# Transformer block: HGRN and retention mixing, SwiGLU feed-forward, two layer norms

A Trainium2 kernel in Tile, and a series of changes to it. Each change is traced through the code, then its result is given.

The kernel processes 1024 prompt tokens and 32 sample tokens (eight sequences of four) as 1056 columns of `X`, which holds each value as a high and a low part so that `group` forms a product from three matmuls per K tile. In the first part the projections run on TensorE while `mixer` generators, queued in `side` and advanced by `tick`, compute scores, states and outputs head by head. In the second part `oproj`, `gu` and `down` work on the three column chunks of `CHB`, and `norm` and `center` generators are interleaved in the same way. PSUM is split into three `pj` banks and five `mx` banks. Tracked accesses to tiles and slot releases order the engines; there are no hand-written semaphores.

## The inputs

The reference program's inputs, by name, type and shape:

~~~text
x_prompt: float32 [1, 1024, 1024]
x_sample: float32 [8, 4, 1024]
state_hgrn: float32 [1, 8, 4, 128, 128]
state_ret: float32 [1, 8, 4, 128, 128]
w_in: float32 [1, 1024, 4096]
lb_logits: float32 [2, 512]
hgrn_norm_g: float32 [1, 4, 128]
ret_norm_g: float32 [1, 4, 128]
w_out: float32 [1, 1024, 1024]
ln1_g: float32 [1, 1024]
ln1_b: float32 [1, 1024]
w_gate: float32 [1, 1024, 2816]
w_up: float32 [1, 1024, 2816]
w_down: float32 [1, 2816, 1024]
ln2_g: float32 [1, 1024]
ln2_b: float32 [1, 1024]
~~~

## The kernel

This version passes the check below.

~~~python
from collections import deque
from contextlib import ExitStack
import numpy as np
import concourse.bass as bass
import concourse.tile as tile
from concourse import mybir
F32 = mybir.dt.float32
F32R = mybir.dt.float32r
I32 = mybir.dt.int32
U8 = mybir.dt.uint8
AF = mybir.ActivationFunctionType
ALU = mybir.AluOpType
P = 128
D = 1024
KT = D // P
NP = 1024
NS = 8
TS = 4
ND = NS * TS
T = NP + ND
C = 128
NCH = NP // C
H = 4
FF = 2816
NF = FF // P
CW = 352
NC3 = T // CW
PAST = 8192
RR = 1.1
RA = 1.3
RB = 1.5
RO = 1.4
RF = 2.0
CHB = [(0, 400), (400, 400), (800, 256)]
CBM = 400
W2 = (6, 5)
PC = 7
TA = True
NH = 5
MAN = False
LP1 = 0
LP2 = -50
MID = True
HP = 500
XG = (1, 3)
XS = 5
W1 = ((1, 2), (1, 2), (1, 2))
QB = 2
TP = 2
PM = (2, 5)
PS = 3
ALPHA = 2.0 ** 0.25
EPS = 1e-5
MAGIC = float(0x5F3759DF)
LEVELS = [1, 2, 4, 8, 16, 32, 64]
SMALL = LEVELS[:5]
B32 = 32
GAM = [1.0 - 2.0 ** (-5 - h) for h in range(H)]
_CI = {}
def _consts():
    parts = []
    off = 0
    def put(name, a):
        nonlocal off
        a = np.asarray(a, np.float64).reshape(P, -1)
        _CI[name] = (off, a.shape[1])
        off += a.shape[1]
        parts.append(a)
    put("ident", np.eye(P))
    put("eye", np.tile(np.eye(B32), (P // B32, 1)))
    put("mean", np.full((P, P), 1.0 / D))
    j = np.arange(P)[:, None]
    i = np.arange(P)[None, :]
    put("dm", np.stack([(i >= j) * g ** (-(j + 1.0)) for g in GAM], 1))
    put("ku", np.stack([g ** (127.0 - np.arange(P)) for g in GAM], 1))
    c = np.ones((P, 2 * H, 9))
    for h, g in enumerate(GAM):
        c[:, H + h, :8] = (g ** (np.arange(P) + 1.0))[:, None]
    put("oc", c)
    put("oc2", c * c / P)
    t = np.arange(ND)
    put("crs", np.broadcast_to(np.stack([g ** (t % TS + 1.0) for g in GAM])[None], (P, H, ND)))
    js, is_ = t[:, None], t[None, :]
    dms = np.zeros((P, H, ND))
    for h, g in enumerate(GAM):
        dms[:ND, h] = ((js // TS == is_ // TS) & (is_ >= js)) * g ** np.maximum(is_ - js, 0.0)
    put("dms", dms)
    us = np.ones((P, H))
    for h, g in enumerate(GAM):
        us[:ND, h] = g ** (TS - 1.0 - t % TS)
    put("us", us)
    ms = np.zeros((P, NS))
    for p in range(96):
        ms[p, (p % ND) // TS] = 1.0
    put("ms", ms)
    put("one", np.ones((P, 1)))
    cst = np.concatenate(parts, 1).astype(np.float32)
    masks = np.zeros((P, len(SMALL), 16), np.float32)
    for l, m in enumerate(SMALL):
        idx = [x for x in range(B32) if x & m]
        for q, x in enumerate(idx):
            for y in range(P):
                z = y % B32
                if not (z & m) and z // (2 * m) == x // (2 * m):
                    masks[y, l, q] = 1
    pos = np.concatenate([np.arange(NP), PAST + np.arange(ND) % TS]).astype(np.float32)
    half = P // 2
    inv = np.power(10000.0, (-np.arange(half, dtype=np.float32) / np.float32(half)).astype(np.float64)).astype(np.float32)
    ang = (pos[None, :] * inv[:, None]).astype(np.float32).astype(np.float64)
    cs = np.stack([np.concatenate([np.cos(ang)] * 2, 0), np.concatenate([-np.sin(ang), np.sin(ang)], 0)], 1)
    return cst, masks.reshape(P, -1), cs.astype(np.float32)
_CST, _MASKS, _CS = _consts()
def body(tc, ctx, a):
    nc = tc.nc
    V, S, G, PE = nc.vector, nc.scalar, nc.gpsimd, nc.tensor
    mul, add, sub = ALU.mult, ALU.add, ALU.subtract
    AX = mybir.AxisListType.X
    const = ctx.enter_context(tc.tile_pool(name="const", bufs=1))
    big = ctx.enter_context(tc.tile_pool(name="big", bufs=1))
    tmp = ctx.enter_context(tc.tile_pool(name="tmp", bufs=1))
    wp = ctx.enter_context(tc.tile_pool(name="wp", bufs=1))
    psb = {}
    def pj():
        return psb["p"].tile([P, 512], F32, tag="pj", name="pj", bufs=psb["pj"])
    def mx():
        return psb["p"].tile([P, 512], F32, tag="mx", name="mx", bufs=8 - psb["pj"])
    X = big.tile([P, 2, KT, T], F32R, name="X")
    cst = const.tile([P, a["cst"].shape[1]], F32, name="cst")
    masks = const.tile([P, len(SMALL), 16], U8, name="masks")
    par = const.tile([P, 2 * H + 4 * KT], F32, name="par")
    lbt = const.tile([P, 2, H], F32, name="lbt")
    wbar = const.tile([P, KT], F32, name="wbar")
    def K_(name):
        o, n = _CI[name]
        return cst[:, o:o + n]
    ident = K_("ident")
    gh = par[:, 0:2 * H]
    l1g, l1b, l2g, l2b = [par[:, 2 * H + i * KT:2 * H + (i + 1) * KT] for i in range(4)]
    side = deque()
    done = set()
    credit = [0.0]
    def step():
        while side:
            try:
                next(side[0][1])
                return True
            except StopIteration:
                done.add(side.popleft()[0])
        return False
    def drain(key):
        while key not in done and any(k == key for k, _ in side):
            step()
    def tick(rate):
        credit[0] += rate
        while credit[0] >= 1.0:
            credit[0] -= 1.0
            if not step():
                credit[0] = 0.0
    def split(hi, lo, src, eng=None):
        S.copy(hi, src)
        (eng or V).tensor_tensor(lo, src, hi.bitcast(F32), op=sub)
    def load_w(src, shape=(P, KT, P), ext=None, eng=None, cen=None, keep=None):
        raw = wp.tile(list(shape), F32, tag="wr", name="wr", bufs=2)
        nc.sync.dma_start(raw, src)
        pool, t = (ext, "x") if ext is not None else (wp, "w")
        hi = pool.tile(list(shape), F32R, tag=t + "h", name=t + "h", bufs=3)
        lo = pool.tile(list(shape), F32R, tag=t + "l", name=t + "l", bufs=3)
        if cen is True:
            mn = tmp.tile([P, 1], F32, tag="mn", name="mn", bufs=2)
            V.tensor_reduce(mn, raw, axis=AX, op=add)
            V.tensor_scalar(mn, mn, -1.0 / shape[1], None, op0=mul)
            V.tensor_scalar(raw, raw, mn, None, op0=add)
        elif cen is not None:
            V.tensor_tensor(raw, raw, cen.unsqueeze(2).to_broadcast(list(shape)), op=sub)
        split(hi, lo, raw, eng or G)
        if keep is not None:
            keep.append(raw)
        return hi, lo
    def newton(dst, var, n):
        y = tmp.tile([P, n], F32, tag="ny", name="ny", bufs=2)
        t = tmp.tile([P, n], F32, tag="nt", name="nt", bufs=2)
        V.tensor_scalar(y.bitcast(I32), var.bitcast(I32), 1, None, op0=ALU.logical_shift_right)
        V.tensor_scalar(y.bitcast(I32), y.bitcast(I32), -1.0, MAGIC, op0=mul, op1=add)
        for it in range(3):
            V.tensor_tensor(t, y, y, op=mul)
            V.scalar_tensor_tensor(t, t, -0.5, var, op0=mul, op1=mul)
            V.scalar_tensor_tensor(dst if it == 2 else y, t, 1.5, y, op0=add, op1=mul)
    def group(out, ls, rs, rate):
        n = len(ls) * 3
        i = 0
        for (lh, ll), (rh, rl) in zip(ls, rs):
            for l, r in ((lh, rh), (lh, rl), (ll, rh)):
                PE.matmul(out, l, r, start=(i == 0), stop=(i == n - 1))
                i += 1
            if i == n // 2:
                tick(rate)
        tick(rate)
    def wk(w):
        return [(w[0][:, k], w[1][:, k]) for k in range(KT)]
    def xk(c0, n):
        return [(X[:, 0, k, c0:c0 + n], X[:, 1, k, c0:c0 + n]) for k in range(KT)]
    with ExitStack() as ctxA:
        psb["p"] = ctxA.enter_context(tc.tile_pool(name="psa", bufs=1, space=bass.MemoryType.PSUM))
        psb["pj"] = 3
        pa = ctxA.enter_context(tc.tile_pool(name="pa", bufs=1))
        def slot(tag, bufs, shape=(P, T), dt=F32):
            return pa.tile(list(shape), dt, tag=tag, name=tag, bufs=bufs)
        q0, k0 = slot("q", 2), slot("k", 2)
        cs = [slot("f", 2) for _ in range(2)]
        xr = [slot(f"M{k}", 1) for k in range(KT)]
        w0 = wp.tile([P, KT, P], F32, tag="wr", name="wr", bufs=2)
        w0h = wp.tile([P, KT, P], F32R, tag="wh", name="wh", bufs=3)
        w0l = wp.tile([P, KT, P], F32R, tag="wl", name="wl", bufs=3)
        xs = pa.tile([P, KT, ND], F32, name="xs")
        for i in range(2):
            ks = slice(4 * i, 4 * i + 4)
            nc.sync.dma_start(w0[:, ks], a["w_in"][4 * H][:, ks])
            split(w0h[:, ks], w0l[:, ks], w0[:, ks])
            for k in range(4 * i, 4 * i + 4):
                nc.sync.dma_start(xr[k][:, 0:CW], a["xT"][k, :, 0:CW])
                split(X[:, 0, k, 0:CW], X[:, 1, k, 0:CW], xr[k][:, 0:CW])
        pre = {4 * H: (w0h, w0l), 5 * H: load_w(a["w_in"][5 * H], eng=V)}
        for c in range(1, NC3):
            sl = slice(c * CW, (c + 1) * CW)
            for k in range(KT):
                nc.sync.dma_start(xr[k][:, sl], a["xT"][k, :, sl])
                split(X[:, 0, k, sl], X[:, 1, k, sl], xr[k][:, sl])
                if c == NC3 - 1:
                    G.tensor_copy(xs[:, k], xr[k][:, NP:T])
            cl = slice(0, CW) if c == 1 else slice(CW, T)
            for i in range(2):
                nc.sync.dma_start(cs[i][:, cl], a["cs"][:, i, cl])
        nc.sync.dma_start(cst, a["cst"])
        nc.sync.dma_start(par, a["par"])
        lraw = pa.tile([P, 2, H], F32, name="lraw")
        nc.sync.dma_start(lraw, a["lb"])
        mraw = pa.tile([P, len(SMALL) * 16], F32, name="mraw")
        nc.sync.dma_start(mraw, a["masks"])
        V.tensor_copy(masks.rearrange("p l n -> p (l n)"), mraw)
        mxl = pa.tile([P, H], F32, name="mxl")
        V.tensor_tensor(mxl, lraw[:, 0], lraw[:, 1], op=ALU.max)
        V.tensor_tensor(lraw, lraw, mxl.unsqueeze(1).to_broadcast([P, 2, H]), op=sub)
        S.activation(lraw, lraw, AF.Exp)
        V.tensor_tensor(mxl, lraw[:, 0], lraw[:, 1], op=add)
        V.reciprocal(mxl, mxl)
        V.tensor_tensor(lbt[:, 0], lraw[:, 0], mxl, op=mul)
        V.tensor_scalar(lbt[:, 1], lbt[:, 0], -1.0, 1.0, op0=mul, op1=add)
        rate = [RR]
        def proj(mt):
            w = pre.pop(mt) if mt in pre else load_w(a["w_in"][mt])
            for c in range(NC3):
                out = pj()[:, :CW]
                group(out, wk(w), xk(c * CW, CW), rate[0])
                yield slice(c * CW, (c + 1) * CW), out
        def sigt():
            return pa.tile([P, CW], F32, tag="sg", name="sg", bufs=3)
        vt = {}
        def proj_v(g, pair):
            raws = []
            ws = [load_w(a["w_v"][g * 2 + pair, kh], (P, 4, 256), eng=V if g and not pair else None, keep=raws) for kh in range(2)]
            v0, v1 = slot("v", 3, (P, NCH, P)), slot("v", 3, (P, NCH, P))
            vs = pa.tile([ND, 256], F32, tag="vs", name="vs", bufs=1)
            vst = pa.tile([96, 256], F32R, tag="vst", name="vst", bufs=1)
            bank = pj()
            for i in range(2):
                for b in range(4):
                    k = b if i == 0 else 4 + b
                    PE.matmul(bank[ND * b:ND * b + ND, :256], xs[:, k], raws[k // 4][:, k % 4], start=(i == 0), stop=(i == 1))
            S.copy(vs, bank[:ND, :256])
            for b in range(1, 4):
                V.tensor_tensor(vs, vs, bank[ND * b:ND * b + ND, :256], op=add)
            wv = [(ws[k // 4][0][:, k % 4], ws[k // 4][1][:, k % 4]) for k in range(KT)]
            for w in range(NCH):
                if w % 2 == 0:
                    bank = pj()
                out = bank[:, (w % 2) * 256:(w % 2) * 256 + 256]
                group(out, xk(w * C, C), wv, rate[0] * 0.72)
                if w % 2 == 1:
                    b4 = bank.rearrange("p (w h d) -> p w h d", w=2, h=2)
                    for hh, v in enumerate((v0, v1)):
                        S.copy(v[:, w - 1:w + 1], b4[:, :, hh])
            S.copy(vst[0:ND], vs)
            S.copy(vst[2 * ND:3 * ND], vs)
            V.tensor_tensor(vst[ND:2 * ND], vs, vst[0:ND].bitcast(F32), op=sub)
            for hh, v in enumerate((v0, v1)):
                vt[g, 2 * pair + hh] = (v, vs[:, hh * P:(hh + 1) * P], vst[:, hh * P:(hh + 1) * P])
        qf = {}
        def proj_hqf(h):
            q, k, f = slot("q", 2), slot("k", 2), slot("f", 2)
            for sl, out in proj(h):
                sg = sigt()
                S.activation(sg, out, AF.Sigmoid)
                V.tensor_tensor(q[:, sl], out, sg, op=mul)
            for sl, out in proj(H + h):
                sg = sigt()
                S.activation(sg, out, AF.Sigmoid)
                V.tensor_scalar(f[:, sl], sg, lbt[:, 1, h:h + 1], lbt[:, 0, h:h + 1], op0=mul, op1=add)
                sg = sigt()
                S.activation(sg, out, AF.Sigmoid, scale=-1.0)
                V.tensor_scalar(k[:, sl], sg, lbt[:, 1, h:h + 1], None, op0=mul)
            qf[0, h] = (q, k, f)
        def proj_rqk(h):
            q, k = (q0, k0) if h == 0 else (slot("q", 2), slot("k", 2))
            gens = [(proj(4 * H + h), q, 1.0), (proj(5 * H + h), k, P ** -0.5)]
            for gen, dst, sc in gens * NC3 if h == 0 else [x for x in gens for _ in range(NC3)]:
                sl, out = next(gen)
                sw = sigt()
                S.activation(sw[0:64], out[64:128], AF.Copy, scale=sc)
                S.activation(sw[64:128], out[0:64], AF.Copy, scale=sc)
                t1 = pa.tile([P, CW], F32, tag="t1", name="t1", bufs=2)
                V.scalar_tensor_tensor(t1, out, sc, cs[0][:, sl], op0=mul, op1=mul)
                G.tensor_tensor(sw, sw, cs[1][:, sl], op=mul)
                V.tensor_tensor(dst[:, sl], t1, sw, op=add)
            qf[1, h] = (q, k, None)
        M = {}
        def gate(g, h):
            drain((g, h))
            m = M[g, h]
            for sl, out in proj((3 if g == 0 else 7) * H + h):
                sg = sigt()
                S.activation(sg, out, AF.Sigmoid)
                V.tensor_tensor(sg, out, sg, op=mul)
                V.tensor_tensor(m[:, sl], m[:, sl], sg, op=mul)
        hat = []
        qm = []
        def hgrn_scores(q, k, f, ats):
            if not hat:
                hat.append(slot("at", 1, (P, NCH, C)))
                G.memset(hat[0], 0.0)
            at = hat[0]
            ain = slot("ain", 1, (P, NCH, B32))
            eye = K_("eye")
            for l, m in enumerate([0] + LEVELS):
                for hf in range(2):
                    c4 = range(4 * hf, 4 * hf + 4)
                    h4 = slice(4 * hf, 4 * hf + 4)
                    smp = hf == 1 and m < TS
                    a_ps = mx()
                    if m <= 16:
                        w = 16 if m else B32
                        def cols(t, o):
                            r = t[:, o:o + B32]
                            return r.rearrange("p (b t m) -> p b t m", t=2, m=m)[:, :, 1] if m else r
                        def into(p0, o):
                            r = a_ps[p0:p0 + B32, o:o + w]
                            return r.rearrange("p (b m) -> p b m", m=m) if m else r
                        for c in c4:
                            for b in range(4):
                                o = c * C + b * B32
                                PE.matmul(into(B32 * b, (c % 4) * w), k[:, o:o + B32], cols(q, o), start=True, stop=True)
                        if smp:
                            PE.matmul(into(0, 4 * w), k[:, NP:T], cols(q, NP), start=True, stop=True)
                    elif m == 32:
                        for c in c4:
                            for b in (0, 2):
                                o = c * C + b * B32
                                PE.matmul(a_ps[B32 * b:B32 * b + B32, (c % 4) * B32:(c % 4 + 1) * B32],
                                          k[:, o:o + B32], q[:, o + B32:o + 2 * B32], start=True, stop=True)
                    else:
                        for c in c4:
                            o = c * C
                            PE.matmul(a_ps[0:64, (c % 4) * 64:(c % 4 + 1) * 64], k[:, o:o + 64], q[:, o + 64:o + C], start=True, stop=True)
                    c0, c1 = hf * (NP // 2), (T if smp else (hf + 1) * (NP // 2))
                    if m == 0:
                        V.tensor_tensor(q[:, c0:c1], q[:, c0:c1], f[:, c0:c1], op=mul)
                        V.tensor_tensor(ain[:, h4], a_ps[:, 0:4 * B32].rearrange("p (c i) -> p c i", c=4),
                                        eye.unsqueeze(1).to_broadcast([P, 4, B32]), op=mul)
                        if smp:
                            V.tensor_tensor(ats, a_ps[:ND, 4 * B32:5 * B32], eye[:ND], op=mul)
                        yield
                        continue
                    qv, kv, fv = [t[:, c0:c1].rearrange("p (b t m) -> p b t m", t=2, m=m) for t in (q, k, f)]
                    n2 = (c1 - c0) // (2 * m)
                    V.tensor_tensor(qv[:, :, 1], qv[:, :, 1], fv[:, :, 0, 0:1].to_broadcast([P, n2, m]), op=mul)
                    V.tensor_tensor(kv[:, :, 0], kv[:, :, 0], fv[:, :, 1, 0:1].to_broadcast([P, n2, m]), op=mul)
                    V.tensor_tensor(fv[:, :, 0, 0], fv[:, :, 0, 0], fv[:, :, 1, 0], op=mul)
                    if m <= 16:
                        mk = masks[:, l - 1].rearrange("p (b m) -> p b m", m=m)
                        V.copy_predicated(
                            ain[:, h4].rearrange("p c (b t m) -> p c b t m", t=2, m=m)[:, :, :, 1],
                            mk.unsqueeze(1).to_broadcast([P, 4, 16 // m, m]),
                            a_ps[:, 0:64].rearrange("p (c b m) -> p c b m", c=4, m=m))
                        if smp:
                            V.copy_predicated(ats.rearrange("p (b t m) -> p b t m", t=2, m=m)[:, :, 1], mk[:ND],
                                              a_ps[:ND, 64:80].rearrange("p (b m) -> p b m", m=m))
                    elif m == 32:
                        for b in (0, 2):
                            r = slice(B32 * b, B32 * b + B32)
                            S.copy(at[r, h4, B32 * (b + 1):B32 * (b + 2)], a_ps[r, 0:4 * B32].rearrange("p (c i) -> p c i", c=4))
                    else:
                        S.copy(at[0:64, h4, 64:C], a_ps[0:64, 0:256].rearrange("p (c i) -> p c i", c=4))
                    yield
            for b in range(4):
                r = slice(B32 * b, B32 * b + B32)
                (S.copy if b % 2 else V.tensor_copy)(at[r, :, r], ain[r])
            return at
        def ret_scores(h, q, k, ats, qs):
            at = slot("at", 1, (P, NCH, C))
            dm = K_("dm").rearrange("p (h i) -> p h i", h=H)[:, h]
            for b in range(2):
                a_ps = mx()
                for c in range(4):
                    cc = slice((4 * b + c) * C, (4 * b + c + 1) * C)
                    PE.matmul(a_ps[:, c * C:(c + 1) * C], k[:, cc], q[:, cc], start=True, stop=True)
                V.tensor_tensor(at[:, 4 * b:4 * b + 4], a_ps.rearrange("p (c i) -> p c i", c=4),
                                dm.unsqueeze(1).to_broadcast([P, 4, C]), op=mul)
                yield
            s_ps = mx()
            PE.matmul(s_ps[:ND, :ND], k[:, NP:T], q[:, NP:T], start=True, stop=True)
            V.tensor_tensor(ats, s_ps[:ND, :ND], K_("dms").rearrange("p (h i) -> p h i", h=H)[:ND, h], op=mul)
            G.tensor_tensor(qs, q[:, NP:T], K_("crs").rearrange("p (h i) -> p h i", h=H)[:, h], op=mul)
            return at
        def mixer(g, h):
            q, k, f = qf.pop((g, h))
            gi = g * H + h
            ss = slot("ss", 1, (P, NS, P))
            nc.sync.dma_start(ss, a["st"][g][0, :, h].rearrange("s d e -> d s e"))
            ats = pa.tile([ND, ND], F32, tag="ats", name="ats", bufs=1)
            vb = []
            if g == 0:
                at = yield from hgrn_scores(q, k, f, ats)
                qs = q[:, NP:T]
            else:
                qs = pa.tile([P, ND], F32, tag="qs", name="qs", bufs=1)
                at = yield from ret_scores(h, q, k, ats, qs)
            v, vs, vst = vt.pop((g, h))
            for b in range(2):
                vb.append(pa.tile([96, 4, P], F32R, tag="vb", name="vb", bufs=2))
                G.tensor_tensor(vb[b], vst.bitcast(F32).unsqueeze(1).to_broadcast([96, 4, P]),
                                K_("ms")[:96, 4 * b:4 * b + 4].unsqueeze(2).to_broadcast([96, 4, P]), op=mul)
            if not qm:
                qm.append(pa.tile([P, NS // 2, 2, ND], F32, tag="qm", name="qm", bufs=1))
                G.memset(qm[0], 0.0)
            for u in range(2):
                G.tensor_copy(qm[0][:, :, u, TS * u:TS * u + TS], qs.rearrange("p (j u r) -> p j u r", u=2, r=TS)[:, :, u])
            tk = slot("tk", 1, (P, NCH, P))
            for b in range(2):
                t_ps = mx()
                for c in range(4):
                    PE.transpose(t_ps[:, c * C:(c + 1) * C], k[:, (4 * b + c) * C:(4 * b + c + 1) * C], ident)
                S.activation(tk[:, 4 * b:4 * b + 4], t_ps.rearrange("p (c d) -> p c d", c=4), AF.Copy,
                             scale=1.0 if g == 0 else K_("ku")[:, h:h + 1])
                yield
            s_ps = mx()
            PE.transpose(s_ps[:ND, :P], k[:, NP:T], ident)
            ks = pa.tile([ND, P], F32, tag="ks", name="ks", bufs=1)
            kst = pa.tile([96, P], F32R, tag="kst", name="kst", bufs=1)
            S.activation(ks, s_ps[:ND, :P], AF.Copy, scale=1.0 if g == 0 else K_("us")[:ND, h:h + 1])
            S.copy(kst[0:ND], ks)
            S.copy(kst[ND:2 * ND], ks)
            V.tensor_tensor(kst[2 * ND:3 * ND], ks, kst[0:ND].bitcast(F32), op=sub)
            st = slot("S", 1, (P, NCH, P))
            for b in range(2):
                d_ps = mx()
                for c in range(4):
                    PE.matmul(d_ps[:, c * P:(c + 1) * P], tk[:, 4 * b + c], v[:, 4 * b + c], start=True, stop=True)
                for c in range(4):
                    cc = 4 * b + c
                    if cc == 0:
                        V.tensor_copy(st[:, 0], d_ps[:, 0:P])
                    else:
                        dec = f[:, cc * C:cc * C + 1] if g == 0 else float(GAM[h] ** C)
                        V.scalar_tensor_tensor(st[:, cc], st[:, cc - 1], dec, d_ps[:, c * P:(c + 1) * P], op0=mul, op1=add)
                yield
            nc.sync.dma_start(a["so"][g][0, 0, h], st[:, NCH - 1])
            os_ps = mx()
            for u in range(2):
                for j in range(4):
                    PE.matmul(os_ps[ND * j:ND * j + ND, :P], qm[0][:, j, u], ss[:, 2 * j + u], start=(u == 0), stop=False)
            for j in range(4):
                PE.matmul(os_ps[ND * j:ND * j + 2 * TS, :P], ats[:, 2 * TS * j:2 * TS * j + 2 * TS], vs, start=False, stop=True)
            ot = slot("tk", 1, (P, NCH, P))
            ots = pa.tile([P, P], F32, tag="ots", name="ots", bufs=1)
            sq = pa.tile([P, NCH + 1], F32, tag="sq", name="sq", bufs=2)
            S.activation(ots, os_ps[:, :P], AF.Square)
            V.tensor_reduce(sq[:, NCH:NCH + 1], ots, axis=AX, op=add)
            yield
            o_ps = []
            for b in range(2):
                o = mx()
                o_ps.append(o)
                for c in range(4):
                    cc = 4 * b + c
                    PE.matmul(o[:, c * P:(c + 1) * P], at[:, cc], v[:, cc], start=True, stop=(cc == 0))
                    if cc:
                        PE.matmul(o[:, c * P:(c + 1) * P], q[:, cc * C:(cc + 1) * C], st[:, cc - 1], start=False, stop=True)
                S.activation(ot[:, 4 * b:4 * b + 4], o.rearrange("p (c d) -> p c d", c=4), AF.Square)
                V.tensor_reduce(sq[:, 4 * b:4 * b + 4], ot[:, 4 * b:4 * b + 4], axis=AX, op=add)
                yield
            V.tensor_tensor(sq, sq, K_("oc2").rearrange("p (h c) -> p h c", c=9)[:, gi], op=mul)
            V.tensor_scalar(sq, sq, EPS, None, op0=add)
            rs = pa.tile([P, NCH + 1], F32, tag="rs", name="rs", bufs=2)
            newton(rs, sq, NCH + 1)
            if g == 1:
                V.tensor_tensor(rs, rs, K_("oc").rearrange("p (h c) -> p h c", c=9)[:, gi], op=mul)
            for b in range(2):
                V.tensor_tensor(ot[:, 4 * b:4 * b + 4], o_ps[b].rearrange("p (c d) -> p c d", c=4),
                                rs[:, 4 * b:4 * b + 4].unsqueeze(2).to_broadcast([P, 4, P]), op=mul)
            V.tensor_scalar(ots, os_ps[:, :P], rs[:, NCH:NCH + 1], None, op0=mul)
            for b in range(2):
                d_ps = mx()
                PE.matmul(d_ps, kst, vb[b].rearrange("p s e -> p (s e)"), start=True, stop=True)
                if g == 0:
                    for s in range(4):
                        s4 = 4 * b + s
                        V.scalar_tensor_tensor(ss[:, s4], ss[:, s4], f[:, NP + TS * s4:NP + TS * s4 + 1],
                                               d_ps[:, s * P:(s + 1) * P], op0=mul, op1=add)
                else:
                    V.scalar_tensor_tensor(ss[:, 4 * b:4 * b + 4], ss[:, 4 * b:4 * b + 4], float(GAM[h] ** TS),
                                           d_ps.rearrange("p (s e) -> p s e", s=4), op0=mul, op1=add)
                yield
            nc.sync.dma_start(a["sso"][g][0, :, h].rearrange("s d e -> d s e"), ss)
            yield
            m = slot(f"M{gi}", 1)
            M[g, h] = m
            gsc = gh[:, gi:gi + 1]
            for b in range(2):
                t_ps = mx()
                for c in range(4):
                    PE.transpose(t_ps[:, c * C:(c + 1) * C], ot[:, 4 * b + c], ident)
                S.activation(m[:, 4 * b * C:(4 * b + 4) * C], t_ps, AF.Copy, scale=gsc)
                yield
            t_ps = mx()
            PE.transpose(t_ps[:, :P], ots, ident)
            S.activation(m[:, NP:T].rearrange("p (j r) -> p j r", j=4), t_ps[:, :P].rearrange("p (j n) -> p j n", j=4)[:, :, :2 * TS],
                         AF.Copy, scale=gsc)
        def mix(g, h):
            rate[0] = RR if g else RA
            side.append(((g, h), mixer(g, h)))
        proj_rqk(0)
        proj_v(1, 0)
        mix(1, 0)
        proj_rqk(1)
        mix(1, 1)
        proj_rqk(2)
        proj_v(1, 1)
        mix(1, 2)
        proj_rqk(3)
        mix(1, 3)
        proj_hqf(0)
        proj_v(0, 0)
        mix(0, 0)
        proj_hqf(1)
        mix(0, 1)
        gate(1, 0)
        proj_hqf(2)
        proj_v(0, 1)
        mix(0, 2)
        gate(1, 1)
        proj_hqf(3)
        mix(0, 3)
        gate(1, 2)
        gate(1, 3)
        gate(0, 0)
        for k in range(KT):
            wrow = wp.tile([P, KT, P], F32, tag="wr", name="wr", bufs=2)
            nc.sync.dma_start(wrow.rearrange("p k n -> p (k n)"), a["w_or"][k])
            V.tensor_reduce(wbar[:, k:k + 1], wrow.rearrange("p k n -> p (k n)"), axis=AX, op=add)
        V.tensor_scalar(wbar, wbar, 1.0 / D, None, op0=mul)
        gate(0, 1)
        gate(0, 2)
        gate(0, 3)
        for c in range(NC3):
            sl = slice(c * CW, (c + 1) * CW)
            for gi in range(2 * H):
                split(X[:, 0, gi, sl], X[:, 1, gi, sl], M[gi // H, gi % H][:, sl])
    with ExitStack() as ctxB:
        psb["p"] = ctxB.enter_context(tc.tile_pool(name="psb", bufs=1, space=bass.MemoryType.PSUM, reuse_waits="tile"))
        psb["pj"] = 3
        pb = ctxB.enter_context(tc.tile_pool(name="pb", bufs=1, reuse_waits="tile"))
        Y = pb.tile([P, KT, T], F32, name="Y")
        def tt(tag, n, bufs=2):
            return pb.tile([P, CBM], F32, tag=tag, name=tag, bufs=bufs)[:, :n]
        def windows(n):
            return list(range(0, n - P, P)) + [n - P]
        def spread(rs, n):
            rb = mx()[:, :n]
            for j, o in enumerate(windows(n)):
                PE.matmul(rb[:, P * j:min(P * j + P, n)], rs[:, j:j + 1].to_broadcast([P, P]), ident[:, P * j - o:P], start=True, stop=True)
            return rb
        def rstd(parts, n):
            offs = windows(n)
            nw = len(offs)
            vp = mx()
            for j, o in enumerate(offs):
                for i, s2 in enumerate(parts):
                    PE.matmul(vp[:, j:j + 1], s2[:, o:o + P], K_("one"), start=(i == 0), stop=(i == len(parts) - 1))
            var = tmp.tile([P, 4], F32, tag="var", name="var", bufs=2)
            V.tensor_scalar(var[:, :nw], vp[:, :nw], 1.0 / D, EPS, op0=mul, op1=add)
            rs = tmp.tile([P, 4], F32, tag="rs3", name="rs3", bufs=2)
            newton(rs[:, :nw], var[:, :nw], nw)
            return rs
        def norm(c, g, b, final, w1=1, w2=2):
            c0, n = CHB[c]
            sl = slice(c0, c0 + n)
            yield
            s2, sb = tt("s2", n), tt("s2", n)
            for m in range(KT):
                y = Y[:, m, sl]
                acc, eng = (sb, G) if m < PS else (s2, V)
                if m in (0, PS):
                    S.activation(acc, y, AF.Square)
                else:
                    q2 = tt("q2", n)
                    S.activation(q2, y, AF.Square)
                    eng.tensor_tensor(acc, acc, q2, op=add)
                if m % 2:
                    yield
            if PS:
                V.tensor_tensor(s2, s2, sb, op=add)
            for _ in range(w1):
                yield
            with tc.high_priority(offset=LP1):
                rs = rstd([s2], n)
            for _ in range(w2):
                yield
            with tc.high_priority(offset=LP2):
                rb = spread(rs, n)
            rbs = tt("mus", n, bufs=1)
            with tc.high_priority(offset=HP):
                S.copy(rbs, rb)
            for m in range(KT):
                y = Y[:, m, sl]
                if m in PM:
                    G.tensor_tensor(y, y, rbs, op=mul)
                else:
                    V.tensor_tensor(y, y, rb, op=mul)
                S.activation(y, y, AF.Identity, bias=b[:, m:m + 1], scale=g[:, m:m + 1])
                if final:
                    nc.sync.dma_start(a["yT"][m, :, sl], y)
                else:
                    split(X[:, 0, m, sl], X[:, 1, m, sl], y, G if m % 2 else V)
                if m % 2 and m < KT - 1:
                    yield
        def mean(zs, n):
            mu = mx()[:, :n]
            PE.matmul(mu, K_("mean"), zs, start=True, stop=True)
            mc = tt("mc", n, bufs=1)
            S.copy(mc, mu)
            return mc
        def center(c):
            c0, n = CHB[c]
            sl = slice(c0, c0 + n)
            zs = tt("zs", n)
            for m in range(1, KT):
                G.tensor_tensor(zs, Y[:, 0, sl] if m == 1 else zs, Y[:, m, sl], op=add)
                yield
            mc = mean(zs, n)
            yield
            for m in range(KT):
                G.tensor_tensor(Y[:, m, sl], Y[:, m, sl], mc, op=sub)
                yield
        def norm_tail(c, parts, g, b):
            c0, n = CHB[c]
            sl = slice(c0, c0 + n)
            rb = spread(rstd(parts, n), n)
            for m in range(KT):
                y = Y[:, m, sl]
                V.tensor_tensor(y, y, rb, op=mul)
                if m % 2:
                    S.activation(y, y, AF.Identity, bias=b[:, m:m + 1], scale=g[:, m:m + 1])
                else:
                    V.tensor_scalar(y, y, g[:, m:m + 1], b[:, m:m + 1], op0=mul, op1=add)
                nc.sync.dma_start(a["yT"][m, :, sl], y)
        wo = {}
        def xload(c, m, zs):
            sl = slice(CHB[c][0], sum(CHB[c]))
            nc.sync.dma_start(Y[:, m, sl], a["xT"][m, :, sl])
            if m:
                G.tensor_tensor(zs, Y[:, 0, sl] if m == 1 else zs, Y[:, m, sl], op=add)
        def xsub(c, zs, after=()):
            n = CHB[c][1]
            sl = slice(CHB[c][0], sum(CHB[c]))
            mc = mean(zs, n)
            for m in range(KT):
                y = Y[:, m, sl]
                if m in after:
                    V.scalar_tensor_tensor(y, mc, -ALPHA, y, op0=mul, op1=add)
                else:
                    (G if m in XG else V).tensor_tensor(y, y, mc, op=sub)
        zx = [tt("zs", n) for _, n in CHB[:2]]
        for m in range(KT):
            xload(0, m, zx[0])
        def oproj(c, ms):
            c0, n = CHB[c]
            sl = slice(c0, c0 + n)
            if c == 1:
                zx.append(tt("zs", CHB[2][1]))
            for i, m in enumerate(ms):
                if m not in wo:
                    wo[m] = load_w(a["w_out"][m], ext=pb if m % 2 else None, cen=wbar)
                    wo.pop(m - 6 if c % 2 == 0 else m + 6, None)
                if c < NC3 - 1:
                    xload(c + 1, i, zx[c + 1])
                out = pj()[:, :n]
                group(out, wk(wo[m]), xk(c0, n), RO)
                V.scalar_tensor_tensor(Y[:, m, sl], Y[:, m, sl], ALPHA, out, op0=mul, op1=add)
                if c == 0 and i == XS:
                    xsub(0, zx[0], ms[:i + 1])
            if c < NC3 - 1:
                xsub(c + 1, zx[c + 1])
            side.append((("n1", c), norm(c, l1g, l1b, False, *W1[c])))
        for c in range(NC3):
            oproj(c, list(range(KT))[::1 - 2 * (c % 2)])
        def gu(i, wg, wu, c, hs, mid=None, eng=None):
            po = []
            for w in (wg, wu):
                out = mx()[:, :CHB[c][1]]
                group(out, wk(w), xk(*CHB[c]), RF)
                po.append(out)
                if mid and w is wg:
                    mid()
            sg = tt("sg2", CHB[c][1])
            hh, hl = hs[c]
            with tc.high_priority(offset=HP):
                S.activation(sg, po[0], AF.Silu)
                V.tensor_tensor(sg, sg, po[1], op=mul)
                split(hh[:, i], hl[:, i], sg, eng)
        def down(c, wd, hs, first, squares=None, tail=False):
            sl = slice(CHB[c][0], sum(CHB[c]))
            outs = {}
            def half(m, i):
                if i == 0:
                    outs[m] = (pj() if m < 3 or not tail else mx())[:, :CHB[c][1]]
                ms = slice(m * P, (m + 1) * P)
                n = 0
                for w, h in ((0, 0), (0, 1), (1, 0)):
                    PE.matmul(outs[m], wd[i][w][:, ms], hs[c][h][:, i], start=(i == 0 and n == 0), stop=(i == 1 and n == 2))
                    n += 1
            for m in range(NH if tail else 0):
                half(m, 0)
            for m in range(KT):
                if m not in outs:
                    half(m, 0)
                half(m, 1)
                y = Y[:, m, sl]
                with tc.high_priority(offset=HP):
                    if first:
                        V.scalar_tensor_tensor(y, y, ALPHA, outs[m], op0=mul, op1=add)
                    else:
                        V.tensor_tensor(y, y, outs[m], op=add)
                    if squares is not None:
                        squares(m, y)
                tick(RF / 2)
        NPAIR = NF // 2
        pend = None
        for p in range(NPAIR):
            ts = (2 * p, 2 * p + 1)
            hs = [None] * NC3
            def halloc(c):
                hs[c] = tuple(pb.tile([P, 2, CBM], F32R, tag=n, name=n, bufs=4)[:, :, :CHB[c][1]] for n in ("hh", "hl"))
            if p == 0:
                ws = [(load_w(a["w_gate"][t], ext=e), load_w(a["w_up"][t], ext=e)) for t, e in zip(ts, (None, pb))]
                for c in range(NC3):
                    halloc(c)
                    drain(("n1", c))
                    for i, (wg, wu) in enumerate(ws):
                        gu(i, wg, wu, c, hs)
            elif p < NPAIR - 1:
                for i, t in enumerate(ts):
                    wg, wu = load_w(a["w_gate"][t]), load_w(a["w_up"][t])
                    for c in range(NC3):
                        if i == 0:
                            halloc(c)
                        gu(i, wg, wu, c, hs)
                        if pend:
                            for cc in range(NC3):
                                down(cc, *pend)
                            if p == PC + 1:
                                for cc in range(NC3):
                                    side.append((("c", cc), center(cc)))
                            pend = None
            else:
                if MAN:
                    ctxB.enter_context(tc.manual_schedule(engines={mybir.EngineType.PE}))
                ws = [(load_w(a["w_gate"][t], ext=e), load_w(a["w_up"][t], ext=e)) for t, e in zip(ts, (None, pb))]
                wd = [load_w(a["w_down"][t], (P, D), ext=e, cen=True) for t, e in zip(ts, (None, pb))]
                def fin(c):
                    if c < NC3 - 1:
                        down(c, wd, hs, False, None, TA)
                        side.append((("n2", c), norm(c, l2g, l2b, True, *(W2 if c else (1, 2)))))
                        return
                    n = CHB[c][1]
                    s2, parts = tt("s2", n), []
                    def squares(m, y):
                        q2 = s2 if m == 0 else tt("q2", n, bufs=QB)
                        S.activation(q2, y, AF.Square)
                        if 0 < m < KT - TP:
                            V.tensor_tensor(s2, s2, q2, op=add)
                        else:
                            parts.append(q2)
                    down(c, wd, hs, False, squares, True)
                    while step():
                        pass
                    norm_tail(c, parts, l2g, l2b)
                for c in range(NC3):
                    halloc(c)
                    for i, (wg, wu) in enumerate(ws):
                        def mid(c=c):
                            if c and MID:
                                fin(c - 1)
                        gu(i, wg, wu, c, hs, mid if i == 0 else None, G if c + i < NC3 else None)
                        if pend and i == 0:
                            for cc in range(NC3):
                                down(cc, *pend)
                            pend = None
                    if not MID and c < NC3 - 1:
                        fin(c)
                fin(NC3 - 1)
                break
            wd = [load_w(a["w_down"][t], (P, D), ext=pb, cen=p > PC or None) for t in ts]
            pend = (wd, hs, p == 0)
_OUT = {
    "yT": (KT, P, T),
    "hp": (1, 1, H, P, P),
    "rp": (1, 1, H, P, P),
    "hs": (1, NS, H, P, P),
    "rs": (1, NS, H, P, P),
}
def _layout(inputs):
    f = lambda n: np.asarray(inputs[n])
    c = np.ascontiguousarray
    x = np.concatenate([f("x_prompt").reshape(NP, D), f("x_sample").reshape(ND, D)], 0)
    w_in = f("w_in")[0]
    w4 = w_in.reshape(KT, P, 8, 512)
    wv = np.stack([w4[:, :, 2], w4[:, :, 6]], 0).reshape(2, 2, 4, P, 2, 256)
    col = lambda n: f(n).reshape(-1, P).T
    ins = {
        "xT": c(x.T).reshape(KT, P, T),
        "w_in": c(w_in.reshape(KT, P, 32, P).transpose(2, 1, 0, 3)),
        "w_v": c(wv.transpose(0, 4, 1, 3, 2, 5)).reshape(4, 2, P, 4, 256),
        "w_out": c(f("w_out")[0].reshape(KT, P, KT, P).transpose(2, 1, 0, 3)),
        "w_or": c(f("w_out")[0].reshape(KT, P, D)),
        "w_gate": c(f("w_gate")[0].reshape(KT, P, NF, P).transpose(2, 1, 0, 3)),
        "w_up": c(f("w_up")[0].reshape(KT, P, NF, P).transpose(2, 1, 0, 3)),
        "w_down": c(f("w_down")[0].reshape(NF, P, D)),
        "lb": c(f("lb_logits").reshape(2, H, P).transpose(2, 0, 1)),
        "par": c(np.concatenate([col("hgrn_norm_g"), col("ret_norm_g"), col("ln1_g"), col("ln1_b"), col("ln2_g"), col("ln2_b")], 1)),
        "sh": c(f("state_hgrn")),
        "sr": c(f("state_ret")),
        "cst": _CST,
        "masks": _MASKS,
        "cs": _CS,
    }
    return ins
def _program(ins):
    import concourse.bacc as _bacc
    nc = _bacc.Bacc("TRN2", target_bir_lowering=False, num_devices=1)
    a = {n: nc.dram_tensor(f"in_{n}", v.shape, mybir.dt.from_np(v.dtype), kind="ExternalInput").ap() for n, v in ins.items()}
    for n, s in _OUT.items():
        a["o_" + n] = nc.dram_tensor(f"out_{n}", s, F32, kind="ExternalOutput").ap()
    a["st"] = [a["sh"], a["sr"]]
    a["so"] = [a["o_hp"], a["o_rp"]]
    a["sso"] = [a["o_hs"], a["o_rs"]]
    a["yT"] = a["o_yT"]
    with tile.TileContext(nc, schedule_with_timeline_sim=True) as tc, ExitStack() as ctx:
        body(tc, ctx, a)
    return nc
def kernel(**inputs):
    from concourse.bass_utils import run_bass_kernel_spmd as _run
    ins = _layout(inputs)
    nc = _program(ins)
    r = _run(nc, [{f"in_{n}": v for n, v in ins.items()}], core_ids=[0]).results[0]
    y = r["out_yT"].reshape(D, T).T
    yp = np.ascontiguousarray(y[:NP]).reshape(1, NP, D)
    ys = np.ascontiguousarray(y[NP:]).reshape(NS, TS, D)
    return yp, ys, r["out_hp"], r["out_rp"], r["out_hs"], r["out_rs"]
~~~

## The check

Each version is built for the chip and then run in the instruction-level simulator with its race detector on. The run must end, and the outputs must be finite and agree with the reference within bounds. A version can fail by a data race (a PSUM bank conflict among them), a semaphore race, a deadlock, NaN or inf, wrong values, a read of memory that it has not written, or a refusal by the build. The simulator fills memory that was never written with NaN and refuses most reads of bytes that still belong to an earlier tile. Tile gives a tile its slot at its first write; tiles of one tag take their slots in the order in which the code first writes them, while other ready work may be reordered; a deadlock over slots is found when the kernel is built.

## Change 1, to the kernel above

~~~diff
--- before.py
+++ after.py
@@ -261,24 +261,17 @@
             v0, v1 = slot("v", 3, (P, NCH, P)), slot("v", 3, (P, NCH, P))
             vs = pa.tile([ND, 256], F32, tag="vs", name="vs", bufs=1)
             vst = pa.tile([96, 256], F32R, tag="vst", name="vst", bufs=1)
-            bank = pj()
-            for i in range(2):
-                for b in range(4):
-                    k = b if i == 0 else 4 + b
-                    PE.matmul(bank[ND * b:ND * b + ND, :256], xs[:, k], raws[k // 4][:, k % 4], start=(i == 0), stop=(i == 1))
-            S.copy(vs, bank[:ND, :256])
-            for b in range(1, 4):
-                V.tensor_tensor(vs, vs, bank[ND * b:ND * b + ND, :256], op=add)
             wv = [(ws[k // 4][0][:, k % 4], ws[k // 4][1][:, k % 4]) for k in range(KT)]
-            for w in range(NCH):
+            for w in range(NCH + 1):
                 if w % 2 == 0:
                     bank = pj()
                 out = bank[:, (w % 2) * 256:(w % 2) * 256 + 256]
-                group(out, xk(w * C, C), wv, rate[0] * 0.72)
+                group(out, xk(w * C if w < NCH else T - C, C), wv, rate[0] * 0.72)
                 if w % 2 == 1:
                     b4 = bank.rearrange("p (w h d) -> p w h d", w=2, h=2)
                     for hh, v in enumerate((v0, v1)):
                         S.copy(v[:, w - 1:w + 1], b4[:, :, hh])
+            S.copy(vs, bank[P - ND:P, :256])
             S.copy(vst[0:ND], vs)
             S.copy(vst[2 * ND:3 * ND], vs)
             V.tensor_tensor(vst[ND:2 * ND], vs, vst[0:ND].bitcast(F32), op=sub)
~~~

In `proj_v`, the sample rows' values now come from a ninth window over the last `C` columns of `X`, replacing the separate matmuls over `xs` and `raws`. Two things are to be checked: whether `bank[P - ND:P, :256]` after the loop holds exactly the sample tokens' rows, and whether `vs` and `vst`, at one slot each, are first written only after earlier mixers' last reads in code order.

With `range(NCH + 1)` the last trip has `w = 8`, which is even, so `bank = pj()` takes a fresh bank and `out` is its columns 0:256. `group` reads `xk(T - C, C)`, columns 928 to 1055 of `X`. Output row r is column 928 + r, so rows 96 to 127 are columns 1024 to 1055, the 32 sample tokens. The copies into `v` need an odd `w`, so `v` keeps its eight chunks. `bank[P - ND:P, :256]` holds exactly the sample rows.

A retention mixer reads `vst` in its third step and `vs` in its seventh. An HGRN mixer, with 16 score yields in front, reads them in its 17th and 21st. At 1.1 credit per tick, mixers (1, 1) and (1, 3) have taken 12 steps when `proj_v(1, 1)` and `proj_v(0, 0)` begin.

When `proj_hqf(2)` starts, mixer (0, 0) stands at step 23 of 29 with 0.4 credit. Twelve ticks of 1.3 and eighteen of 0.936 give 32 steps, which puts mixer (0, 1) at step 27 before `S.copy(vs, bank[P - ND:P, :256])`. Both slots' last reads precede the new first writes.

Verdict: it passes the check.

Result: the version passed the check.

## Change 2, to the kernel above

~~~diff
--- before.py
+++ after.py
@@ -93,6 +93,7 @@
     for p in range(96):
         ms[p, (p % ND) // TS] = 1.0
     put("ms", ms)
+    put("mq", np.broadcast_to((np.arange(NS)[:, None] == t[None, :] // TS)[None], (P, NS, ND)))
     put("one", np.ones((P, 1)))
     cst = np.concatenate(parts, 1).astype(np.float32)
     masks = np.zeros((P, len(SMALL), 16), np.float32)
~~~

The change adds a constant block `mq` of `NS * ND` columns to the packed constants, ahead of `one`, and adds no code that reads it. Two things are to be checked: whether the wider `cst` tile still fits in SBUF beside the other pools open with it, and whether the offsets in `_CI` still lead `K_` to the right columns for `one` and every other block.

The block has 8 * 32 = 256 columns, so `cst` grows from 1217 to 1473 columns, 5892 bytes per partition and 5920 once padded to 32. With `masks`, `par`, `lbt` and `wbar` the const pool takes 6240 bytes. `X` takes 67584, the `tmp` tags 448, and the eight 4096-byte slots of `wp` 32768. That is 107040 bytes before `pa` opens.

In `pa`, the fourteen `q`, `k`, `f` and `M` slots take 59136 bytes, `v`, `at`, `ss`, `tk`, `S` and `vb` 32768, `sg` and `t1` 7040, `xs`, `vs`, `vst`, `ain` and `qm` 5120, `ks`, `kst` and `ots` 1536, and the small tiles 896: 106496 in all. The sum is 213536. The Trainium skill's SBUF page leaves about 208 KiB, 212992 bytes, beside the descriptor scratch. By this count the pool `pa` is over by 544 bytes.

`put` stores `(off, a.shape[1])` before advancing `off`, so `one` moves from 1216 to 1472 and `K_` follows it. The offsets are right, but `pa` cannot be placed.

Verdict: the build refuses it.

Result: the version was refused by the build.

~~~text
ValueError: Not enough space for pool "pa" with 104 kb per partition, max_allocated=0 in MemoryType.SB. There was 103.3125 kb per partition left
  Pool allocated at kernel.py:206
  line 863, in kernel: nc = _program(ins)
  line 857, in _program: with tile.TileContext(nc, schedule_with_timeline_sim=True) as tc, ExitStack() as ctx:
~~~

## Change 3, to the kernel above

~~~diff
--- before.py
+++ after.py
@@ -274,11 +274,12 @@
                 if w % 2 == 0:
                     bank = pj()
                 out = bank[:, (w % 2) * 256:(w % 2) * 256 + 256]
-                group(out, xk(w * C, C), wv, rate[0] * 0.72)
+                group(out, xk(w * C if w < NCH else T - C, C), wv, rate[0] * 0.72)
                 if w % 2 == 1:
                     b4 = bank.rearrange("p (w h d) -> p w h d", w=2, h=2)
                     for hh, v in enumerate((v0, v1)):
                         S.copy(v[:, w - 1:w + 1], b4[:, :, hh])
+            S.copy(vs, bank[P - ND:P, :256])
             S.copy(vst[0:ND], vs)
             S.copy(vst[2 * ND:3 * ND], vs)
             V.tensor_tensor(vst[ND:2 * ND], vs, vst[0:ND].bitcast(F32), op=sub)
~~~

In `proj_v`, the change gives `group` a conditional start column and, after the window loop, copies `bank[P - ND:P, :256]` into `vs`, keeping the earlier sample matmuls. Two things are to be checked: whether the loop over `w` reaches a window that starts at `T - C`, and whether the `bank` held after the loop carries the sample tokens' values in the rows copied over `vs`.

The loop header is still `for w in range(NCH):`, so `w` runs from 0 to 7. The condition `w < NCH` is true on all eight trips and the start column is always `w * C`. No window starts at `T - C` = 928; the last one starts at 896 and ends at 1023, one column short of the first sample token.

In the loop a new `bank` is taken only at even `w`. After the loop `bank` is therefore the one taken at `w = 6`: window 6 in columns 0:256 and window 7 in columns 256:512. Rows 96 to 127 of `bank[P - ND:P, :256]` are tokens 768 + 96 = 864 to 895 of the prompt. `S.copy(vs, bank[P - ND:P, :256])` writes them over the sample values that the four-way sum over `xs` and `raws` had put in `vs`.

`vst` is then built from this `vs`. The mixers read `vs` in the `ats` matmul and `vst` through `vb` in the state update, so the sample tokens' outputs and sample states come from prompt values. Of the value tiles the prompt path reads only `v`, and it stays right.

Verdict: it gives wrong values.

Result: the version gave wrong values.

~~~text
output 0 (1, 1024, 1024): relative error 1.765e-06 (under 2e-2 is asked for); farthest at (0, 223, 115): -11.048338890075684 for -11.048253059387207
output 1 (8, 4, 1024): relative error 9.882e-01 (under 2e-2 is asked for); farthest at (1, 0, 576): 23.401611328125 for -12.738062858581543
output 2 (1, 1, 4, 128, 128): relative error 1.429e-06 (under 2e-2 is asked for); farthest at (0, 0, 1, 33, 60): -1.2078862190246582 for -1.207890272140503
output 3 (1, 1, 4, 128, 128): relative error 8.015e-07 (under 2e-2 is asked for); farthest at (0, 0, 3, 87, 122): 0.6144735813140869 for 0.6144712567329407
output 4 (1, 8, 4, 128, 128): relative error 1.101e+00 (under 2e-2 is asked for); farthest at (0, 0, 1, 68, 122): 0.7987917065620422 for -1.3784053325653076
[cut]
~~~

## Change 4, on top of change 1

~~~diff
--- before.py
+++ after.py
@@ -93,6 +93,7 @@
     for p in range(96):
         ms[p, (p % ND) // TS] = 1.0
     put("ms", ms)
+    put("mq", np.broadcast_to((np.arange(NS)[:, None] == t[None, :] // TS)[None], (P, NS, ND)))
     put("one", np.ones((P, 1)))
     cst = np.concatenate(parts, 1).astype(np.float32)
     masks = np.zeros((P, len(SMALL), 16), np.float32)
@@ -159,7 +160,7 @@
     def split(hi, lo, src, eng=None):
         S.copy(hi, src)
         (eng or V).tensor_tensor(lo, src, hi.bitcast(F32), op=sub)
-    def load_w(src, shape=(P, KT, P), ext=None, eng=None, cen=None, keep=None):
+    def load_w(src, shape=(P, KT, P), ext=None, eng=None, cen=None):
         raw = wp.tile(list(shape), F32, tag="wr", name="wr", bufs=2)
         nc.sync.dma_start(raw, src)
         pool, t = (ext, "x") if ext is not None else (wp, "w")
@@ -173,8 +174,6 @@
         elif cen is not None:
             V.tensor_tensor(raw, raw, cen.unsqueeze(2).to_broadcast(list(shape)), op=sub)
         split(hi, lo, raw, eng or G)
-        if keep is not None:
-            keep.append(raw)
         return hi, lo
     def newton(dst, var, n):
         y = tmp.tile([P, n], F32, tag="ny", name="ny", bufs=2)
@@ -211,7 +210,6 @@
         w0 = wp.tile([P, KT, P], F32, tag="wr", name="wr", bufs=2)
         w0h = wp.tile([P, KT, P], F32R, tag="wh", name="wh", bufs=3)
         w0l = wp.tile([P, KT, P], F32R, tag="wl", name="wl", bufs=3)
-        xs = pa.tile([P, KT, ND], F32, name="xs")
         for i in range(2):
             ks = slice(4 * i, 4 * i + 4)
             nc.sync.dma_start(w0[:, ks], a["w_in"][4 * H][:, ks])
@@ -225,8 +223,6 @@
             for k in range(KT):
                 nc.sync.dma_start(xr[k][:, sl], a["xT"][k, :, sl])
                 split(X[:, 0, k, sl], X[:, 1, k, sl], xr[k][:, sl])
-                if c == NC3 - 1:
-                    G.tensor_copy(xs[:, k], xr[k][:, NP:T])
             cl = slice(0, CW) if c == 1 else slice(CW, T)
             for i in range(2):
                 nc.sync.dma_start(cs[i][:, cl], a["cs"][:, i, cl])
@@ -256,8 +252,7 @@
             return pa.tile([P, CW], F32, tag="sg", name="sg", bufs=3)
         vt = {}
         def proj_v(g, pair):
-            raws = []
-            ws = [load_w(a["w_v"][g * 2 + pair, kh], (P, 4, 256), eng=V if g and not pair else None, keep=raws) for kh in range(2)]
+            ws = [load_w(a["w_v"][g * 2 + pair, kh], (P, 4, 256), eng=V if g and not pair else None) for kh in range(2)]
             v0, v1 = slot("v", 3, (P, NCH, P)), slot("v", 3, (P, NCH, P))
             vs = pa.tile([ND, 256], F32, tag="vs", name="vs", bufs=1)
             vst = pa.tile([96, 256], F32R, tag="vst", name="vst", bufs=1)
@@ -315,7 +310,6 @@
                 V.tensor_tensor(sg, out, sg, op=mul)
                 V.tensor_tensor(m[:, sl], m[:, sl], sg, op=mul)
         hat = []
-        qm = []
         def hgrn_scores(q, k, f, ats):
             if not hat:
                 hat.append(slot("at", 1, (P, NCH, C)))
@@ -421,11 +415,8 @@
                 vb.append(pa.tile([96, 4, P], F32R, tag="vb", name="vb", bufs=2))
                 G.tensor_tensor(vb[b], vst.bitcast(F32).unsqueeze(1).to_broadcast([96, 4, P]),
                                 K_("ms")[:96, 4 * b:4 * b + 4].unsqueeze(2).to_broadcast([96, 4, P]), op=mul)
-            if not qm:
-                qm.append(pa.tile([P, NS // 2, 2, ND], F32, tag="qm", name="qm", bufs=1))
-                G.memset(qm[0], 0.0)
-            for u in range(2):
-                G.tensor_copy(qm[0][:, :, u, TS * u:TS * u + TS], qs.rearrange("p (j u r) -> p j u r", u=2, r=TS)[:, :, u])
+            qm = pa.tile([P, NS, ND], F32, tag="qm", name="qm", bufs=1)
+            G.tensor_tensor(qm, qs.unsqueeze(1).to_broadcast([P, NS, ND]), K_("mq").rearrange("p (s i) -> p s i", s=NS), op=mul)
             tk = slot("tk", 1, (P, NCH, P))
             for b in range(2):
                 t_ps = mx()
@@ -457,16 +448,15 @@
                 yield
             nc.sync.dma_start(a["so"][g][0, 0, h], st[:, NCH - 1])
             os_ps = mx()
-            for u in range(2):
-                for j in range(4):
-                    PE.matmul(os_ps[ND * j:ND * j + ND, :P], qm[0][:, j, u], ss[:, 2 * j + u], start=(u == 0), stop=False)
-            for j in range(4):
-                PE.matmul(os_ps[ND * j:ND * j + 2 * TS, :P], ats[:, 2 * TS * j:2 * TS * j + 2 * TS], vs, start=False, stop=True)
+            PE.matmul(os_ps[:ND, :P], ats, vs, start=True, stop=False)
+            for s in range(NS):
+                PE.matmul(os_ps[:ND, :P], qm[:, s], ss[:, s], start=False, stop=(s == NS - 1))
             ot = slot("tk", 1, (P, NCH, P))
-            ots = pa.tile([P, P], F32, tag="ots", name="ots", bufs=1)
+            ots = pa.tile([ND, P], F32, tag="ots", name="ots", bufs=1)
             sq = pa.tile([P, NCH + 1], F32, tag="sq", name="sq", bufs=2)
-            S.activation(ots, os_ps[:, :P], AF.Square)
-            V.tensor_reduce(sq[:, NCH:NCH + 1], ots, axis=AX, op=add)
+            V.memset(sq[:, NCH:NCH + 1], 0.0)
+            S.activation(ots, os_ps[:ND, :P], AF.Square)
+            V.tensor_reduce(sq[:ND, NCH:NCH + 1], ots, axis=AX, op=add)
             yield
             o_ps = []
             for b in range(2):
@@ -489,7 +479,7 @@
             for b in range(2):
                 V.tensor_tensor(ot[:, 4 * b:4 * b + 4], o_ps[b].rearrange("p (c d) -> p c d", c=4),
                                 rs[:, 4 * b:4 * b + 4].unsqueeze(2).to_broadcast([P, 4, P]), op=mul)
-            V.tensor_scalar(ots, os_ps[:, :P], rs[:, NCH:NCH + 1], None, op0=mul)
+            V.tensor_scalar(ots, os_ps[:ND, :P], rs[:ND, NCH:NCH + 1], None, op0=mul)
             for b in range(2):
                 d_ps = mx()
                 PE.matmul(d_ps, kst, vb[b].rearrange("p s e -> p (s e)"), start=True, stop=True)
@@ -514,9 +504,8 @@
                 S.activation(m[:, 4 * b * C:(4 * b + 4) * C], t_ps, AF.Copy, scale=gsc)
                 yield
             t_ps = mx()
-            PE.transpose(t_ps[:, :P], ots, ident)
-            S.activation(m[:, NP:T].rearrange("p (j r) -> p j r", j=4), t_ps[:, :P].rearrange("p (j n) -> p j n", j=4)[:, :, :2 * TS],
-                         AF.Copy, scale=gsc)
+            PE.transpose(t_ps[:, :ND], ots, ident[:ND, :ND])
+            S.activation(m[:, NP:T], t_ps[:, :ND], AF.Copy, scale=gsc)
         def mix(g, h):
             rate[0] = RR if g else RA
             side.append(((g, h), mixer(g, h)))
@@ -770,7 +759,7 @@
                 wd = [load_w(a["w_down"][t], (P, D), ext=e, cen=True) for t, e in zip(ts, (None, pb))]
                 def fin(c):
                     if c < NC3 - 1:
-                        down(c, wd, hs, False, None, TA)
+                        down(c, wd, hs, False)
                         side.append((("n2", c), norm(c, l2g, l2b, True, *(W2 if c else (1, 2)))))
                         return
                     n = CHB[c][1]
~~~

The sample output becomes one accumulation over `ND` rows using a `qm` masked by the new `mq`; `xs` and `keep` go, and for `c < NC3 - 1` `fin` calls `down` without `tail`. Two things are to be checked: whether the matmuls into `os_ps[:ND, :P]` give each sample row only its own sequence's state, and whether column `NCH` of `sq` is written on all partitions before `newton` reads it.

`mq` is 1 where `s` equals i // 4. The GpSimd multiply writes all of `qm`, 8 by 32 columns, so `qm[:, s]` is zero outside sequence s's four columns. The `ats` matmul into `os_ps[:ND, :P]` has `start=True`; the eight state matmuls have `start=False` on the same rows and add. Row i therefore receives `ss[:, i // 4]` alone, and `ats` is zero outside its 4 by 4 blocks. The rows are in token order, so `t_ps[:, :ND]` matches `m[:, NP:T]`.

`V.memset(sq[:, NCH:NCH + 1], 0.0)` writes 128 partitions and the reduce then overwrites the first 32. The two reduces over `ot` write columns 0 to 7, all ahead of `newton`. Rows 32 to 127 of the last column become `EPS`, which is finite, and the scaling of `ots` reads only `rs[:ND, NCH:NCH + 1]`.

For space, `mq` adds 1024 bytes to `cst` and the removed `xs` held 8 * 32 * 4 = 1024; `qm` keeps its size, and mixers run one after another, so its one slot is read out before the next mixer writes it. The const pool also stays open beside `pb`, whose tiles take 103168 bytes, less than the 105472 that `pa` now takes. With `tail=False`, `down` opens one `pj` bank per `m`, runs six matmuls and adds it to `y`.

Verdict: it passes the check.

Result: the version passed the check.

## Change 5, on top of change 4

~~~diff
--- before.py
+++ after.py
@@ -592,14 +592,12 @@
                 V.tensor_tensor(s2, s2, sb, op=add)
             for _ in range(w1):
                 yield
-            with tc.high_priority(offset=LP1):
-                rs = rstd([s2], n)
+            rs = rstd([s2], n)
             for _ in range(w2):
                 yield
-            with tc.high_priority(offset=LP2):
-                rb = spread(rs, n)
+            rb = spread(rs, n)
             rbs = tt("mus", n, bufs=1)
-            with tc.high_priority(offset=HP):
+            with tc.high_priority(offset=500):
                 S.copy(rbs, rb)
             for m in range(KT):
                 y = Y[:, m, sl]
@@ -694,7 +692,7 @@
                     mid()
             sg = tt("sg2", CHB[c][1])
             hh, hl = hs[c]
-            with tc.high_priority(offset=HP):
+            with tc.high_priority(offset=500):
                 S.activation(sg, po[0], AF.Silu)
                 V.tensor_tensor(sg, sg, po[1], op=mul)
                 split(hh[:, i], hl[:, i], sg, eng)
@@ -759,7 +757,7 @@
                 wd = [load_w(a["w_down"][t], (P, D), ext=e, cen=True) for t, e in zip(ts, (None, pb))]
                 def fin(c):
                     if c < NC3 - 1:
-                        down(c, wd, hs, False)
+                        down(c, wd, hs, False, None, TA)
                         side.append((("n2", c), norm(c, l2g, l2b, True, *(W2 if c else (1, 2)))))
                         return
                     n = CHB[c][1]
~~~

The change drops the priority blocks around `rstd` and `spread` in `norm`, writes 500 for `HP` in two places, and passes `TA` as `tail` to `down` in `fin`. Two things are to be checked: whether the `mx` slots suffice, without a cyclic wait, for `gu`, `norm` and the early halves of `down`, and whether each `outs[m]` accumulates both halves before `y` reads it.

`mx` has 8 - 3 = 5 slots. In `gu`, `mid` calls `fin(c - 1)` while `po[0]` is open. The early halves of `m` 0 to 2 take three `pj` banks; 3 and 4 take two `mx` slots. `tick` steps only the front of `side`, and a `norm` there holds one `mx` tile: `vp` is read inside `rstd`, then `rb` stays open across yields. That makes four. `m` 5 to 7 open one at a time after tiles 3 and 4 have been read, and the up group sees only `po[0]`, `po[1]` and `rb`.

So at each first write in code order, some slot belongs to a tile whose accesses all lie earlier. Data dependencies point backward too, and later tiles of a tag cannot overtake, so the earliest waiting instruction can run under any priority.

`half(m, 0)` starts the group at `n == 0` and `half(m, 1)` stops it at `n == 2`: six matmuls. Each `outs[m]` is its own 2 KiB bank, and the Trainium skill's PSUM page says that a starting matmul clears bits of its own bank only. The add into `y` follows `half(m, 1)` and depends on its writes.

Verdict: it passes the check.

Result: the version passed the check.
